# A change to a kernel

A Trainium2 kernel in raw Bass. Each change is traced through the code before it is run; then its result is given, and at the end why.

## The inputs

From the reference program:

~~~python
D_MODEL = 1024
BATCH = 1
SEQ = 512
DEPTH = 1
DEC_BATCH = 8
DEC_SEQ = 1
PAST_LEN = 2048
PAGE_SIZE = 128
HEAD_DIM = 64
D_MIX = D_MODEL
GROUP_W = D_MIX // 4
C_CONV = GROUP_W
H_NSA = GROUP_W // HEAD_DIM
H_MOBA = GROUP_W // HEAD_DIM
C_POOL = GROUP_W
CONV_W = 31
L_CMP = 32
CMP_STRIDE = 16
L_SEL = 64
N_SEL = 16
WINDOW = 512
MOBA_BLOCK = 256
MOBA_TOPK = 3
POOL_WINDOWS = (2, 4, 8, 16)
POOL_GROUPS = len(POOL_WINDOWS)
POOL_GW = C_POOL // POOL_GROUPS
POOL_MAX = max(POOL_WINDOWS)
D_FF = 4 * D_MODEL
ALPHA = (2 * DEPTH) ** 0.25
BETA = (8 * DEPTH) ** -0.25
LN_EPS = 1e-5
Q_CHUNK = 64
WIN_QBLOCK = 128
ATTN_SCALE = HEAD_DIM ** -0.5
N_CONV_IN = 2 * C_CONV
N_NSA_Q = H_NSA * HEAD_DIM
N_NSA_KV = 6 * HEAD_DIM
N_NSA_G = 3 * H_NSA
N_MOBA_IN = 3 * H_MOBA * HEAD_DIM
N_POOL_IN = C_POOL
N_IN = N_CONV_IN + N_NSA_Q + N_NSA_KV + N_NSA_G + N_MOBA_IN + N_POOL_IN
IN_SPLITS = tuple(int(s) for s in np.cumsum([N_CONV_IN, N_NSA_Q, N_NSA_KV, N_NSA_G, N_MOBA_IN]))
~~~

The reference program's inputs, by name, type and shape:

~~~text
x_prompt: float32 [1, 512, 1024]
x_sample: float32 [8, 1, 1024]
cache_moba_kv: float32 [1, 160, 128, 2, 4, 64]
cache_nsa_kv: float32 [1, 160, 128, 4, 64]
state_nsa_win: float32 [1, 8, 512, 2, 64]
state_conv: float32 [1, 8, 30, 256]
state_pool: float32 [1, 8, 15, 256]
page_table: int32 [8, 16]
w_in: float32 [1, 1024, 2188]
conv_dw: float32 [1, 31, 256]
conv_dw_b: float32 [1, 256]
conv_ln_g: float32 [1, 256]
conv_ln_b: float32 [1, 256]
conv_pw: float32 [1, 256, 256]
nsa_cmp_pos: float32 [1, 2, 32, 64]
nsa_cmp_w1: float32 [1, 2, 2048, 64]
nsa_cmp_w2: float32 [1, 2, 64, 64]
pool_w: float32 [1, 4, 64, 64]
pool_scale: float32 [1, 256]
w_out: float32 [1, 1024, 1024]
ln1_g: float32 [1, 1024]
ln1_b: float32 [1, 1024]
w_up: float32 [1, 1024, 4096]
w_down: float32 [1, 4096, 1024]
ln2_g: float32 [1, 1024]
ln2_b: float32 [1, 1024]
~~~

## The kernel

This version passes the check below. Parts that the changes do not touch are left out, as marked.

~~~python
import concourse.bass as bass
from concourse import mybir
from contextlib import ExitStack
import numpy as np
F32 = mybir.dt.float32
F32R = mybir.dt.float32r
I32 = mybir.dt.int32
ALU = mybir.AluOpType
ACT = mybir.ActivationFunctionType
AX = mybir.AxisListType
P = 128
D = 1024
KT = D // P
T, B = 512, 8
NT = T + B
HALF = NT // 2
H, HD = 4, 64
PAGE, PAGES = 128, 16
NPOOL = 160
NCHUNK = 128
NCMP = NCHUNK - 1
NCMP_P = T // 16 - 1
NSELB = 33
CW = 31
# ... lines 25 to 28 left out
NG = 4
# ... lines 30 to 40 stand in the diff
for _kind, _g in (("up", 0), ("up", 1), ("down", 0), ("up", 2), ("down", 1), ("up", 3), ("down", 2), ("down", 3)):
# ... lines 42 to 46 left out
C_ID, C_CAUS, C_CMPM, C_COVER, C_DELTA, C_HM, C_INVC, C_INVW = 0, 128, 256, 380, 413, 421, 425, 457
NCONST = 459
# ... lines 49 to 51 left out
UNITS = [(_k, _h, _i) for _i in range(QT) for _h in range(H) for _k in ("cmp", "sel", "win")]
UNITS += [("moba", _h, _i) for _i in range(QT) for _h in range(H)]
NU = len(UNITS)
# ... lines 55 to 57 left out
FIRST = [u == 0 or GROUP[u] != GROUP[u - 1] for u in range(NU)]
# ... lines 59 to 66 stand in the diff
    tl += [("xsplit", k) for k in range(KT)]
    tl += [("split", 0)]
    def panel(i, mid=()):
# ... lines 70 to 74 left out
        out.append(("mm", i))
# ... lines 76 to 96 stand in the diff
            tl.append(("cmpp", 0))
            pending = [("kv", 0)]
        if i == 2:
            tl.append(("qn", 0))
        if 3 <= i < 11:
# ... lines 102 to 142 stand in the diff
        tl += panel(i)
# ... lines 144 to 149 left out
ACC = []
for _s in TL:
# ... lines 152 to 155 left out
    if _s[0] == "cpw":
        ACC += [("cpw", 0), ("cpw", 1)]
# ... lines 158 to 163 stand in the diff
    if kind == "mm":
# ... lines 165 to 168 left out
def nread(key):
    r = reader(key)
    return sum(reader(k) == r for k in ACC[:ACC_NO[key] + 1])
# ... lines 172 to 186 stand in the diff
    return USES[bank].index(step)
def build(nc, a, o):
    ctx = ExitStack()
    with ctx:
        def sem(name):
            return ctx.enter_context(nc.semaphore(name))
        at = [16512]
        def place(name, shape, dt=F32, offset=None):
            size = 4
            for s in shape[1:]:
                size *= s
            if offset is None:
                offset = at[0]
                at[0] += (size + 31) // 32 * 32
            return nc.alloc_sbuf_tensor_at(name, shape, dt, offset=offset)
        o_xres = at[0]
        xres = place("xres", [P, KT, NT])
        o_op = at[0]
# ... lines 205 to 211 left out
        zT = place("zT", [P, NSLOT, NT])
        o_a = at[0]
# ... lines 214 to 220 left out
        PT = place("PT", [P, 2, T], F32, o_a + 16384 + 4096)
# ... lines 222 to 228 stand in the diff
        relu = place("relu", [P, 2, NT], F32, o_after_hid)
# ... lines 230 to 232 left out
        zc = place("zc", [P, 2, CW - 1 + T], F32, o_m)
        sc = place("sc", [P, 2, B, CW], F32, o_m + 4352)
        yc = place("yc", [P, 2, NT], F32, o_m + 6336)
        pa = place("pa", [P, T], F32, o_m + 10496)
# ... lines 237 to 243 stand in the diff
        zs = place("zs", [B, 12, P])
        cst = place("cst", [P, NCONST])
# ... lines 246 to 248 left out
        QM = place("QM", [P, 2, B, 32])
        vc = place("vc", [P, B, HD])
# ... lines 251 to 269 stand in the diff
        Pm = place("Pm", [P, 2, P], F32, o_z)
        o_g = o_z + S_CG * NT * 4
# ... lines 272 to 282 stand in the diff
        nmW, lW = st[:, 128:136], st[:, 136:144]
        nmM, gM, lM = st[:, 144:176], st[:, 176:208], st[:, 208:240]
        nmC, lC = st[:, 240:242], st[:, 242:244]
        g0 = st[:, 244:246]
        ident = cst[:, C_ID:C_ID + P]
        stats = ([nmS[:, :, p] for p in range(8)] + [lS[:, :, p] for p in range(8)],
                 [nmW, lW] + [nmM.rearrange("p (b s) -> p s b", s=4)[:, k, :] for k in range(4)]
                 + [gM.rearrange("p (b s) -> p s b", s=4)[:, k, :] for k in range(4)],
                 [lM.rearrange("p (b s) -> p s b", s=4)[:, k, :] for k in range(4)])
# ... lines 292 to 298 stand in the diff
        def bank_read(eng, k, step):
            eng.wait_ge(bfree[k], nth(k, step) + 1)
        raw_in = [sem(f"raw_in{i}") for i in range(NRAW)]
        x_in, small_in, w1_in, ids_in = sem("x_in"), sem("small_in"), sem("w1_in"), sem("ids_in")
# ... lines 303 to 309 stand in the diff
        const_done = sem("const_done")
        vch, ach, pch, vtap, vln = sem("vector_chain"), sem("scalar_chain"), sem("gpsimd_chain"), sem("tap_done"), sem("ln_scaled")
        xc_done, cmp_mm, cmp_t1, cmp_u, cmp_th, hid_done, kv_mm, kc_done = (
            sem("xc_done"), sem("cmp_mm"), sem("cmp_t1"), sem("cmp_u"), sem("cmp_th"), sem("hid_done"), sem("kv_mm"), sem("kc_done"))
        qn_done, qm_done = sem("qn_done"), sem("qm_done")
        ssel_mm, ssel_sub, ssel_exp = sem("ssel_mm"), sem("ssel_sub"), sem("ssel_exp")
        glu_done, conv_done = sem("glu_done"), sem("conv_done")
        zr_mm, zr_done, zc_mm, vn_done, gate_t, gate_done = sem("zr_mm"), sem("zr_done"), sem("zc_mm"), sem("vn_done"), sem("gate_t"), sem("gate_done")
# ... lines 318 to 320 left out
        pool_d, pool_mm, pool_done = sem("pool_d"), sem("pool_mm"), sem("pool_done")
        cm_mm, cd_done, csq_done, cv_mm, cstd, cn_done, cth, cact, cpw_mm, cpw_done = (
            sem("cm_mm"), sem("cd_done"), sem("csq_done"), sem("cv_mm"), sem("cstd"), sem("cn_done"), sem("cth"),
            sem("cact"), sem("cpw_mm"), sem("cpw_done"))
        bfree = [sem(f"bank_free{k}") for k in range(4)]
# ... lines 326 to 329 left out
        ms_mm, mmax, mexp, mt_mm, mpt, mp_mm, om_done = (
            sem("ms_mm"), sem("mmax"), sem("mexp"), sem("mt_mm"), sem("mpt"), sem("mp_mm"), sem("om_done"))
# ... lines 332 to 334 left out
        pscaled, st_mm, spt, spt2, spv_mm, md_done, mpv_mm, fin_o, fin_mm, fin_done = (
            sem("pscaled"), sem("st_mm"), sem("spt"), sem("spt2"), sem("spv_mm"), sem("md_done"), sem("mpv_mm"),
            sem("fin_o"), sem("fin_mm"), sem("fin_done"))
# ... lines 338 to 344 left out
        def _(sp_):
# ... lines 346 to 356 left out
            def page(b, n):
                return sp_.value_load(page_ids[0:1, b * PAGES + n:b * PAGES + n + 1], min_val=0, max_val=NPOOL - 1)
            def load_unit(q):
                b = q // 4
                for p in range(4):
                    v = page(b, q % 4 * 4 + p)
                    sp_.dma_start(moba_ring[q % 4][:, p, :],
                                  a["moba_pages"][bass.ds(v, 1)].rearrange("a p n -> (a p) n")).then_inc(moba_in[q % 4], 16)
            for kind, n, *part in TL:
# ... lines 366 to 387 left out
                elif kind == "load_post":
                    sp_.wait_ge(ssel_mm, B)
                    sp_.wait_ge(kc_done, B + 1)
                    sp_.dma_start(winK[:, :, :], a["winK"]).then_inc(win_in, 16)
# ... lines 392 to 428 stand in the diff
                        v = page(B - 1, p)
                        sp_.dma_start(selV[B - 1][:, p, :],
                                      a["selv_pages"][bass.ds(v, 1)].rearrange("a p n -> (a p) n")).then_inc(selv_in, 16)
# ... lines 432 to 434 left out
                elif kind == "ln" and n == 1:
                    for k in range(KT):
# ... lines 437 to 444 stand in the diff
        def _(pe):
# ... lines 446 to 454 stand in the diff
                key = ("mm", i)
                out = acc(key)
                if q == 0:
                    acc_wait(key)
# ... lines 459 to 539 left out
            def pv(u):
# ... lines 541 to 548 stand in the diff
                base = HD * (h % 2)
# ... lines 550 to 552 left out
                else:
                    src, off = {"sel": (0, 0), "win": (0, HD), "moba": (1 + h // 2, base)}[kind]
# ... lines 555 to 558 left out
            def bank(k, step):
# ... lines 560 to 565 stand in the diff
                    panel(n, *part)
# ... lines 567 to 580 left out
                elif kind == "zcols":
# ... lines 582 to 587 left out
                    last.then_inc(zc_mm, 1)
                    for t in range(QT):
# ... lines 590 to 608 stand in the diff
                    if 2 <= n < NU + 2:
# ... lines 610 to 645 left out
                elif kind == "ctr":
                    bank(1, step)
                    pe.wait_ge(csc_done, 1)
                    for c in range(2):
                        last = nc.tensor.transpose(psum[0:NCMP, 1, c * P:(c + 1) * P], Pc[:, c, 0:NCMP], ident)
# ... lines 651 to 662 stand in the diff
                    bank(0, step)
# ... lines 664 to 670 left out
                    last.then_inc(win_mm, 1)
# ... lines 672 to 704 stand in the diff
                    last.then_inc(stat_mm, 1)
# ... lines 706 to 714 left out
                elif kind == "spv":
# ... lines 716 to 733 left out
                    for w in range(4):
                        mm(out, PTw[:, b % 2, w, :], winV[:, b, w, :], start=False, stop=False, skip_group_check=True)
# ... lines 736 to 752 stand in the diff
                    bank(0, step)
# ... lines 754 to 763 stand in the diff
# ... lines 764 to 777 left out
        def _(act):
            fn = nc.scalar.activation
            steps = [0]
            def chain(ins):
                steps[0] += 1
                ins.then_inc(ach, 1)
                act.wait_ge(ach, steps[0])
# ... lines 785 to 787 left out
            for step in TL:
# ... lines 789 to 835 left out
                elif kind == "kv":
# ... lines 837 to 841 left out
                    else:
                        fn(kcT[:, n - 1, 0:NCMP], psum[0:HD, 5, 0:NCMP], ACT.Copy, scale=0.5)
                        fn(vc[0:NCMP, n - 1, :], psum[0:NCMP, 5, 256:256 + HD], ACT.Copy, scale=0.5).then_inc(kc_done, 1)
                elif kind == "zcols":
                    act.wait_ge(zc_mm, 1)
                    fn(gT[:, :, :], psum[:, 4, 0:QT * NGATE].rearrange("p (a b) -> p a b", a=QT), ACT.Tanh, scale=0.5).then_inc(gate_t, 1)
# ... lines 848 to 863 stand in the diff
# ... lines 864 to 869 left out
                        fn(PB[:, u % 2, 0:m], psum[:, 4 + u % 2, 0:m], ACT.Exp, bias=ps_small[:, u % 2:u % 2 + 1],
                           accum_out=ps_small[:, 4 + u % 2:5 + u % 2]).then_inc(exp_done, 1)
# ... lines 872 to 881 left out
                    if n >= 3 and LAST[n - 3]:
                        u = n - 3
                        ukind, h, i = UNITS[u]
                        base = HD * (h % 2)
                        slot = (S_MQ if ukind == "moba" else S_Q) + h // 2
                        act.wait_ge(pv_done, u + 1)
# ... lines 888 to 894 stand in the diff
# ... lines 895 to 903 left out
                elif kind == "cpw":
                    for m in range(2):
                        act.wait_ge(cpw_mm, m + 1)
                        fn(zview(zT[:, S_CA + m, :]), acc(("cpw", m))[:, :, 0:HALF], ACT.Copy, scale=0.5).then_inc(acc_read[0], 1)
                elif kind == "csc":
                    bank_read(act, 0, step)
# ... lines 910 to 941 stand in the diff
                    fn(eb[:, 2].rearrange("p h s -> p (h s)"), eb[:, 2].rearrange("p h s -> p (h s)"), ACT.Exp).then_inc(comb_exp, 1)
                elif kind == "back":
                    act.wait_ge(back_mm, 1)
                    fn(Wt[:, :, :], psum[:, 0, 0:13 * B].rearrange("p (s b) -> p s b", b=B), ACT.Copy).then_inc(bfree[0], 1)
                    fn(g0, psum[:, 1, 0:2], ACT.Copy).then_inc(bfree[1], 1)
                elif kind == "spv":
                    act.wait_ge(st_mm, n + 1)
# ... lines 949 to 957 stand in the diff
                        base = HD * (h % 2)
# ... lines 959 to 998 left out
            def chain(ins):
                steps[0] += 1
                ins.then_inc(pch, 1)
                pool.wait_ge(pch, steps[0])
# ... lines 1003 to 1051 left out
        def _(dve):
            tt, ts, stt, red = nc.vector.tensor_tensor, nc.vector.tensor_scalar, nc.vector.scalar_tensor_tensor, nc.vector.tensor_reduce
            steps = [0]
            def chain(ins):
                steps[0] += 1
                ins.then_inc(vch, 1)
                dve.wait_ge(vch, steps[0])
            def zview(ap):
                return ap.rearrange("p (a b) -> p a b", a=2)
            def spread(ap, m):
                return ap.unsqueeze(len(ap.shape)).to_broadcast(list(ap.shape) + [m])
            def spread_at(ap, axis, m):
                shape = list(ap.shape)
                return ap.unsqueeze(axis).to_broadcast(shape[:axis] + [m] + shape[axis:])
            up_no = 0
            taps = 0
            for step in TL:
# ... lines 1069 to 1220 left out
                elif kind == "win":
# ... lines 1222 to 1228 left out
                    red(lW, Pwin[:, :, :], AX.X, ALU.add).then_inc(win_l, 1)
                elif kind == "mu":
# ... lines 1231 to 1243 stand in the diff
                    dve.wait_ge(stat_mm, n + 1)
# ... lines 1245 to 1268 left out
                elif kind == "comb":
# ... lines 1270 to 1275 left out
                    tmp = WB[:, 0:2, :].rearrange("p a b -> p (a b)").rearrange("p (h d) -> p h d", h=H)
# ... lines 1277 to 1285 stand in the diff
                        nc.vector.memset(LL[:, :, at_], 1.0)
# ... lines 1287 to 1341 left out
                elif kind == "spv":
# ... lines 1343 to 1345 left out
                    for k in range(2):
# ... lines 1347 to 1351 left out
                        last.then_inc(bfree[k], 1)
# ... lines 1353 to 1370 stand in the diff
                    tt(opL[:, n, :], zT[:, MIX_SLOT[n], :], opH[:, n, :].bitcast(F32), ALU.subtract).then_inc(mixl, 1)
                elif kind == "evac" and OUT0 <= n < FF0:
                    dve.wait_ge(mm_done, n + 1)
# ... lines 1374 to 1423 left out
        for s, base in ((S_MQ, 0), (S_MK, 256), (S_MV, 512)):
# ... lines 1425 to 1430 left out
    for kind, g, n in FFN:
# ... lines 1432 to 1441 left out
    win = x["state_nsa_win"][0]
# ... lines 1443 to 1449 left out
    def put(at, v, rows=slice(0, P)):
# ... lines 1451 to 1466 left out
        lo = HD * (g % 2)
        put(V_PO + g // 2 * P + lo, x["pool_w"][0, g], slice(lo, lo + HD))
    cst = np.zeros((P, NCONST), np.float32)
# ... lines 1470 to 1473 left out
        last = 16 * np.arange(NCMP_P) + 31
# ... lines 1475 to 1525 left out
~~~

## The check

Each version is built for the chip and then run in the instruction-level simulator with its race detector on. The run must end, and the outputs must be finite and agree with the reference within bounds. A version can fail by a data race, a semaphore race, a deadlock, NaN or inf, wrong values, a read of memory that it has not written, or a refusal by the build. The simulator fills memory that was never written with NaN and refuses most reads of bytes that still belong to an earlier tile.

## Change 1, to the kernel above

~~~diff
--- before.py
+++ after.py
@@ -30,11 +30,12 @@
 QT = T // P
 S_CMP, S_Q, S_KSEL, S_KWIN, S_V, S_GATE, S_CA, S_CG, S_PO, S_MQ, S_MK, S_MV = 0, 1, 3, 4, 5, 6, 7, 9, 11, 13, 15, 17
 NSLOT = 19
-PANEL_SLOT = [S_CMP, S_Q, S_Q + 1, S_CA, S_CA + 1, S_CG, S_CG + 1, S_GATE, S_KSEL, S_V, S_PO, S_PO + 1,
-              S_MQ, S_MQ + 1, S_MK, S_MK + 1, S_MV, S_MV + 1]
+PANEL_SLOT = [S_CMP, S_Q, S_Q + 1, S_CA, S_CA + 1, S_CG, S_CG + 1, S_PO, S_PO + 1, S_MQ, S_MQ + 1,
+              S_GATE, S_KSEL, S_V, S_MK, S_MK + 1, S_MV, S_MV + 1]
 N_IN_PANELS = len(PANEL_SLOT)
 GATE_PANEL = PANEL_SLOT.index(S_GATE)
 NGATE = 12
+ROW_SLOTS = [(S_GATE, S_KSEL, S_V, S_KWIN), (S_Q, S_Q + 1, S_MQ, S_MQ + 1), (S_MK, S_MK + 1, S_MV, S_MV + 1)]
 MIX_SLOT = [S_CA, S_CA + 1, S_Q, S_Q + 1, S_MQ, S_MQ + 1, S_PO, S_PO + 1]
 OUT0 = N_IN_PANELS
 FFN = []
@@ -59,8 +60,8 @@
 LAST = [u == NU - 1 or GROUP[u] != GROUP[u + 1] for u in range(NU)]
 MU = B * 4
 LAG = 3
-ATT_PANEL = 12
-PER_PANEL = 4
+ATT_PANEL = 14
+PER_PANEL = 5
 TAPS = [(k, t) for k in range(CW) for t in range(2)]
 def timeline():
     tl = [("load_panel", 0), ("load_x", 0), ("load_panel", 1), ("load_small", 0), ("load_panel", 2), ("load_nsa", 0)]
@@ -76,21 +77,35 @@
         out += list(mid)
         out.append(("evac", i))
         return out
-    def pieces(i, lo, hi, mid=()):
+    def spread(first, n, extras):
+        out = []
+        for q in range(n):
+            out.append(("att", first + q))
+            out += extras[q * len(extras) // n:(q + 1) * len(extras) // n]
+        return out
+    def pieces(i, first, n, extras):
         out = [s for s in panel(i) if s[0] not in ("mm", "evac")]
-        n = hi - lo
-        for q in range(n):
-            out += [("mm", i, q, n), ("att", lo + q)]
-        return out + list(mid) + [("evac", i)]
-    first_tap, last_tap = 7, 15
-    per = -(-len(TAPS) // (last_tap - first_tap + 1))
+        q = 0
+        for s in spread(first, n, extras):
+            if s[0] == "att":
+                out.append(("mm", i, q, n))
+                q += 1
+            out.append(s)
+        return out + [("evac", i)]
+    taps = [int(len(TAPS) * f) for f in (0, 0.22, 0.44, 0.66, 0.88, 1)]
     pending = []
     att = 0
+    extras = {14: [("ctr", 0), ("zrow", 0), ("zrow", 1), ("cimp", 0)],
+              15: [("mu", 1), ("mu", 2), ("mu", 3)],
+              16: [("mu", 4), ("mu", 5), ("mu", 6), ("mu", 7)],
+              17: [("mu", 8), ("mu", 9), ("mu", 10), ("mu", 11)]}
     for i in range(N_IN_PANELS):
         if i >= ATT_PANEL:
-            tl += pieces(i, att, att + PER_PANEL)
+            tl += pieces(i, att, PER_PANEL, extras[i])
             att += PER_PANEL
         else:
+            if i == 13:
+                pending += [("csc", 0), ("win", 0)]
             tl += panel(i, pending)
         pending = [("kv", i - 3 + 1)] if 3 <= i < 11 else []
         if i == 0:
@@ -102,41 +117,32 @@
             tl.append(("nsa", i - 3))
             if i < 10:
                 tl.append(("load_nsa", i - 2))
-        if i == PANEL_SLOT.index(S_CG + 1):
+        if i == 6:
             tl.append(("glu", 0))
-        if first_tap <= i <= last_tap:
-            tl.append(("taps", (per * (i - first_tap), min(per * (i - first_tap + 1), len(TAPS)))))
-        if i == PANEL_SLOT.index(S_PO + 1):
-            tl += [("out_p", 0), ("pdiff", 0)]
-        if i == ATT_PANEL - 1:
-            tl += [("load_post", 0), ("zcols", 0)]
+        if 7 <= i < 12:
+            tl.append(("taps", (taps[i - 7], taps[i - 6])))
+        if i == 8:
+            tl += [("out_early", 0), ("pdiff", 0)]
+        if i == 10:
+            tl += [("pool", 0), ("pdiff", 1), ("qm", 0)]
+        if i == 11:
+            tl += [("load_post", 0)]
+        if i == 12:
+            tl += [("pool", 1), ("cmean", 0), ("out_conv", 0)]
         if i == 13:
-            tl.append(("qm", 0))
-        if i in (13, 15):
-            tl.append(("pool", (i - 13) // 2))
-        if i == 13:
-            tl.append(("pdiff", 1))
-        if i == 16:
-            tl.append(("cmean", 0))
-        if i == 17:
-            tl.append(("cvar", 0))
+            tl += [("cvar", 0), ("zcols", 0), ("mu", 0)]
+        if i == 14:
+            tl += [("cpw", 0), ("load_lo", 0)]
     tl += [("out_z", 0)]
-    tl += [("att", att), ("att", att + 1), ("cpw", 0)]
-    att += 2
-    side = [("zrow", 0), ("vrow", 0), ("csc", 0), ("mu", 0), ("ctr", 0), ("mu", 1), ("cimp", 0), ("mu", 2), ("win", 0)]
-    side += [("mu", u) for u in range(3, MU + 2)]
+    side = [("zrow", 2), ("vrow", 0), ("vrow", 1)]
+    for u in range(12, MU + 2):
+        side += [("mu", u), ("selv", u - 12)]
+    side += [("selv", k) for k in range(MU + 2 - 12, 4 * (B - 1))]
     side += [("stat", k) for k in range(3)] + [("comb", 0), ("back", 0)]
     for b in range(B):
         side += [("spv", b)] + ([("load_panel", OUT0 + b)] if b < NRAW else [])
     side += [("split", OUT0), ("mpv", 0), ("fin", 0)]
-    n = len(side)
-    done = 0
-    for u in range(att, NU + LAG):
-        tl.append(("att", u))
-        want = (u - att + 1) * n // (NU + LAG - att)
-        tl += side[done:want]
-        done = want
-    tl += side[done:]
+    tl += spread(att, NU + LAG - att, side)
     tl += [("load_x", 1)]
     tl += [("msplit", k) for k in range(KT)]
     for i in range(OUT0, FF0):
@@ -158,6 +164,8 @@
     if _s[0] == "ln":
         ACC += [("lnm", _s[1]), ("lnv", _s[1])]
 NACC1 = ACC.index(("mm", OUT0))
+NACC0 = ACC.index(("mm", 13))
+PAIR = [1 if NACC0 <= n < NACC1 else n % 2 for n in range(len(ACC))]
 ACC_NO = {k: n for n, k in enumerate(ACC)}
 def reader(key):
     kind, n = key
@@ -172,15 +180,17 @@
 USES = [[], [], [], []]
 for _s in [s for s in TL if s[0] in ("zrow", "vrow", "csc", "ctr", "cimp", "win", "mu", "stat", "back", "spv", "mpv", "fin")]:
     _k, _n = _s
-    _banks = {"zrow": (0, 1, 2), "vrow": (3, 0), "csc": (0,), "ctr": (1,), "cimp": (0, 2), "win": (0, 1), "back": (0, 1), "fin": (0, 1)}.get(_k, ())
+    _banks = {"csc": (0,), "ctr": (1,), "cimp": (0, 1), "win": (0, 1), "back": (0, 1), "fin": (0, 1)}.get(_k, ())
+    if _k in ("zrow", "vrow"):
+        _banks = (_n % 2,)
     if _k == "mu":
-        _banks = ((_n % 2,) if _n < MU else ()) + ((2,) if 1 <= _n <= MU else ()) + ((3,) if _n >= 2 else ())
+        _banks = ((0,) if _n < MU else ()) + ((1,) if _n >= 1 else ())
     if _k == "stat":
         _banks = ((0, 1, 2, 3), (0, 1, 2), (0,))[_n]
     if _k == "spv":
         _banks = (0, 1, 2)
     if _k == "mpv":
-        _banks = (2,)
+        _banks = (1, 2)
     for _b in _banks:
         USES[_b].append(_s)
 def nth(bank, step):
@@ -222,7 +232,7 @@
         moba_hi = place("moba_hi", [P, 2, 4, 512], F32, o_a + 24576)
         moba_ring = [moba_hi[:, 0], moba_hi[:, 1], moba_lo[:, 0], moba_lo[:, 1]]
         selV = [place(f"selV{b}", [P, PAGES, HD], F32, o_raw + b * PAGES * HD * 4 if b < B - 1 else o_a + 24576) for b in range(B)]
-        WB = place("WB", [B, 13, P], F32, o_a)
+        WB = place("WB", [B, 13, P], F32, o_op)
         hidH = [place(f"hidH{g}", [P, KT, NT], F32R, o_z + g * 2 * KT * NT * 4) for g in range(2)]
         hidL = [place(f"hidL{g}", [P, KT, NT], F32R, o_z + (2 * g + 1) * KT * NT * 4) for g in range(2)]
         o_after_hid = o_z + 4 * KT * NT * 4
@@ -237,7 +247,7 @@
         pb = place("pb", [P, NT], F32, o_m + 12544)
         sp = place("sp", [P, 2, B, 16], F32, o_m + 14624)
         Psel = place("Psel", [P, B, 512], F32, o_xres)
-        OM = place("OM", [P, MU, 256], F32, o_op)
+        OM = place("OM", [P, MU, HD], F32, o_a)
         kcT = place("kcT", [HD, B, P])
         Pwin = place("Pwin", [P, B, P], F32, at[0] - 4096)
         Vn = place("Vn", [P, 3, QT, P])
@@ -251,19 +261,21 @@
         kcp = place("kcp", [P, 32])
         vcp = place("vcp", [P, HD])
         xc = place("xc", [P, 16, 34], F32, o_a + 16384 + 12288)
+        o_hu = at[0]
         hu = place("hu", [P, 3, P])
+        own = place("own", [P, 256], F32, o_hu)
         bias = place("bias", [P, 1])
         gT = place("gT", [P, QT, NGATE])
         Pc = place("Pc", [P, 2, P])
         PcT = place("PcT", [P, 2, P])
         PTm2 = place("PTm2", [P, 2, P], F32, o_z + 1024)
-        PTs = place("PTs", [P, 2, 2, 8, H], F32, o_a + 7584)
+        PTs = place("PTs", [P, 2, 2, 8, H], F32, o_op + 8192)
         PTw = place("PTw", [P, 2, 4, H])
         st = place("st", [P, 256])
         ps_small = place("ps_small", [P, 32])
         mean1024 = place("mean1024", [P, P])
         mean256 = place("mean256", [P, P])
-        zeros = place("zeros", [P, P], F32, o_a + 2560)
+        zeros = place("zeros", [P, P], F32, o_op + 6656)
         onesc = place("onesc", [P, 2])
         epsc = onesc[:, 1:2]
         onesc = onesc[:, 0:1]
@@ -272,11 +284,12 @@
         gdiag = place("gdiag", [B, B, 32], F32, o_g)
         wnew = place("wnew", [B, 3, B, H], F32, o_g + 1024)
         eb = place("eb", [B, 3, H, 55], F32, o_g + 1408)
-        Wd = place("Wd", [P, B, 4, H], F32, o_a + 6656)
-        Wt = place("Wt", [P, 13, B], F32, o_a + 7168)
+        Wd = place("Wd", [P, B, 4, H], F32, o_op + 7168)
+        Wt = place("Wt", [P, 13, B], F32, o_op + 7680)
         oc = place("oc", [P, 2, HD])
-        On = place("On", [P, 2, HD], F32, o_a + 2048)
-        Om = place("Om", [P, 2, 256], F32, o_a)
+        On = place("On", [P, 2, HD], F32, o_op + 10240)
+        Om = place("Om", [P, 2, HD], F32, o_op + 10752)
+        newV = place("newV", [P, 2, 256], F32, o_op + 11264)
         sm = place("sm", [B, 376])
         page_ids = place("page_ids", [1, B * PAGES], I32)
         nmS, lS = st[:, 0:64].rearrange("p (b s) -> p b s", b=B), st[:, 64:128].rearrange("p (b s) -> p b s", b=B)
@@ -292,7 +305,7 @@
         assert at[0] <= 229344, at[0]
         psum = ctx.enter_context(nc.psum_tensor("psum", [P, 8, 512], F32))
         def acc(key):
-            p = ACC_NO[key] % 2
+            p = PAIR[ACC_NO[key]]
             return psum[:, 2 * p:2 * p + 2, :]
         def read(eng, key):
             eng.wait_ge(acc_read[reader(key)], nread(key))
@@ -303,7 +316,8 @@
         nsa_in = [sem(f"nsa_in{i}") for i in range(2)]
         moba_in = [sem(f"moba_in{i}") for i in range(4)]
         win_in, selv_in, state_in = sem("win_in"), sem("selv_in"), sem("state_in")
-        out_state, out_z, out_y, out_p, out_rows = sem("out_state"), sem("out_z"), sem("out_y"), sem("out_p"), sem("out_rows")
+        out_state, out_z, out_y, out_early, out_conv, out_rows = (
+            sem("out_state"), sem("out_z"), sem("out_y"), sem("out_early"), sem("out_conv"), sem("out_rows"))
         xh_done, xl_done = sem("xh_done"), sem("xl_done")
         h_done, l_done, mm_done = sem("h_done"), sem("l_done"), sem("mm_done")
         acc_read = [sem("acc_read_by_scalar"), sem("acc_read_by_vector")]
@@ -392,37 +406,43 @@
                     sp_.dma_start(winV[:, :, :, :], a["winV"]).then_inc(win_in, 16)
                     load_unit(0)
                     load_unit(1)
-                elif kind == "out_p":
+                elif kind == "out_early":
                     read(sp_, ("mm", PANEL_SLOT.index(S_PO + 1)))
-                    sp_.dma_start(o["pool_prompt"], zT[:, S_PO:S_PO + 2, T - 15:T]).then_inc(out_p, 16)
+                    sp_.dma_start(o["z_cmp"], zT[:, S_CMP, :]).then_inc(out_early, 16)
+                    sp_.dma_start(o["pool_prompt"], zT[:, S_PO:S_PO + 2, T - 15:T]).then_inc(out_early, 16)
+                elif kind == "out_conv":
+                    sp_.wait_ge(glu_done, 2)
+                    sp_.dma_start(o["conv_prompt"], zc[:, :, T:T + CW - 1]).then_inc(out_conv, 16)
+                    sp_.dma_start(o["conv_sample"], sc[:, :, :, 1:CW]).then_inc(out_conv, 16)
+                    sp_.wait_ge(pool_d, 1)
+                    sp_.dma_start(o["pool_sample"], sp[:, :, :, 1:16]).then_inc(out_conv, 16)
+                elif kind == "load_lo":
+                    sp_.wait_ge(conv_done, 1)
+                    sp_.wait_ge(cpw_mm, 2)
+                    sp_.wait_ge(pool_mm, 2)
+                    sp_.wait_ge(out_conv, 16 * 3)
+                    load_unit(2)
+                    load_unit(3)
                 elif kind == "out_z":
                     read(sp_, ("mm", N_IN_PANELS - 1))
-                    sp_.dma_start(o["z_cmp"], zT[:, S_CMP, :]).then_inc(out_z, 16)
                     sp_.dma_start(o["z_ksel"], zT[0:HD, S_KSEL, :]).then_inc(out_z, 16)
                     sp_.dma_start(o["z_kwin"], zT[0:HD, S_KWIN, :]).then_inc(out_z, 16)
                     sp_.dma_start(o["z_v"], zT[:, S_V, :]).then_inc(out_z, 16)
                     sp_.dma_start(o["z_moba"], zT[:, S_MK:S_MK + 4, :]).then_inc(out_z, 16)
-                    sp_.wait_ge(glu_done, 2)
-                    sp_.dma_start(o["conv_prompt"], zc[:, :, T:T + CW - 1]).then_inc(out_z, 16)
-                    sp_.dma_start(o["conv_sample"], sc[:, :, :, 1:CW]).then_inc(out_z, 16)
-                    sp_.wait_ge(pool_d, 1)
-                    sp_.dma_start(o["pool_sample"], sp[:, :, :, 1:16]).then_inc(out_z, 16)
-                elif kind == "zrow":
-                    sp_.wait_ge(conv_done, 1)
-                    sp_.wait_ge(cpw_mm, 2)
-                    sp_.wait_ge(pool_mm, 2)
-                    sp_.wait_ge(out_z, 16 * 8)
-                    load_unit(2)
+                elif kind == "zrow" and n == 0:
                     bank_read(sp_, 0, ("zrow", 0))
-                    bank_read(sp_, 2, ("zrow", 0))
                     sp_.dma_start(o["win_sample"][:, T - 1, 0:HD], zs[:, 3, 0:HD]).then_inc(out_rows, 16)
                     sp_.dma_start(o["win_sample"][:, T - 1, HD:P], zs[:, 2, HD:P]).then_inc(out_rows, 16)
-                elif kind == "mu" and n < MU:
-                    u = n
-                    if u + 3 < MU:
-                        if u + 3 >= 4:
-                            sp_.wait_ge(mp_mm, u)
-                        load_unit(u + 3)
+                elif kind == "mu" and 4 <= n + 3 < MU:
+                    sp_.wait_ge(mp_mm, n)
+                    load_unit(n + 3)
+                elif kind == "selv" and n % 3 < 2:
+                    if n == 0:
+                        sp_.wait_ge(mm_done, N_IN_PANELS)
+                    for p in range(4 * n, 4 * n + 4):
+                        v = page(p // PAGES, p % PAGES)
+                        sp_.dma_start(selV[p // PAGES][:, p % PAGES, :],
+                                      a["selv_pages"][bass.ds(v, 1)].rearrange("a p n -> (a p) n")).then_inc(selv_in, 16)
                 elif kind == "stat" and n == 0:
                     sp_.wait_ge(mp_mm, MU - 3)
                     for p in range(PAGES):
@@ -437,8 +457,9 @@
                         sp_.wait_ge(ln_n, KT + k + 1)
                         sp_.dma_start(o["y"][:, k, :], xres[:, k, :]).then_inc(out_y, 16)
             sp_.wait_ge(out_state, 16)
-            sp_.wait_ge(out_z, 16 * 8)
-            sp_.wait_ge(out_p, 16)
+            sp_.wait_ge(out_z, 16 * 4)
+            sp_.wait_ge(out_early, 32)
+            sp_.wait_ge(out_conv, 48)
             sp_.wait_ge(out_rows, 32)
             sp_.wait_ge(out_y, 16 * KT)
         @block.tensor
@@ -446,9 +467,10 @@
             mm = nc.tensor.matmul
             def acc_wait(key):
                 n = ACC_NO[key]
-                if n >= 2:
-                    read(pe, ACC[n - 2])
-                if n in (NACC1, NACC1 + 1):
+                last = [m for m in range(n) if PAIR[m] == PAIR[n]]
+                if last:
+                    read(pe, ACC[last[-1]])
+                if n >= NACC1 and n < NACC1 + 2:
                     for k in range(4):
                         pe.wait_ge(bfree[k], len(USES[k]))
             def panel(i, q=0, parts=1):
@@ -541,8 +563,7 @@
                 kind, h, i = UNITS[u]
                 pe.wait_ge(pt_done, u + 1)
                 if kind == "moba":
-                    bank_read(pe, 3, ("vrow", 0))
-                    bank_read(pe, 0, ("vrow", 0))
+                    bank_read(pe, h // 2, ("vrow", h // 2))
                 g = GROUP[u]
                 if FIRST[u] and g >= 2:
                     pe.wait_ge(o_done, g - 1)
@@ -560,6 +581,8 @@
                 n = nth(k, step)
                 if n:
                     pe.wait_ge(bfree[k], n)
+                else:
+                    read(pe, ACC[max(m for m in range(NACC1) if PAIR[m] == k // 2)])
             for step in TL:
                 kind, n, *part = step
                 if kind == "mm":
@@ -590,19 +613,18 @@
                         last = nc.tensor.transpose(psum[:, 5, t * P:(t + 1) * P], zT[:, S_V, t * P:(t + 1) * P], ident)
                     last.then_inc(zc_mm, 1)
                 elif kind == "zrow":
-                    read(pe, ACC[NACC1 - 1])
-                    read(pe, ACC[NACC1 - 2])
-                    for j, slot in enumerate((S_GATE, S_KSEL, S_V, S_KWIN, S_Q, S_Q + 1, S_MQ, S_MQ + 1, S_MK, S_MK + 1, S_MV, S_MV + 1)):
-                        m = NGATE if j == 0 else P
-                        last = nc.tensor.transpose(psum[0:B, j // 4, j % 4 * P:j % 4 * P + m], zT[0:m, slot, T:NT], ident[0:m, 0:m])
+                    bank(n % 2, step)
+                    read(pe, ("mm", max(PANEL_SLOT.index(s - (s == S_KWIN)) for s in ROW_SLOTS[n])))
+                    for j, slot in enumerate(ROW_SLOTS[n]):
+                        m = NGATE if slot == S_GATE else P
+                        last = nc.tensor.transpose(psum[0:B, n % 2, j * P:j * P + m], zT[0:m, slot, T:NT], ident[0:m, 0:m])
                     last.then_inc(zr_mm, 1)
                 elif kind == "vrow":
-                    for src, slot in ((1, S_MV), (2, S_MV + 1)):
-                        bk = (3, 0)[src - 1]
-                        bank(bk, step)
-                        for t in range(QT):
-                            last = nc.tensor.transpose(psum[:, bk, t * P:(t + 1) * P], zT[:, slot, t * P:(t + 1) * P], ident)
-                        last.then_inc(zc_mm, 1)
+                    bank(n % 2, step)
+                    read(pe, ("mm", PANEL_SLOT.index(S_MV + n)))
+                    for t in range(QT):
+                        last = nc.tensor.transpose(psum[:, n % 2, t * P:(t + 1) * P], zT[:, S_MV + n, t * P:(t + 1) * P], ident)
+                    last.then_inc(zc_mm, 1)
                 elif kind == "att":
                     if n < NU:
                         qk(n)
@@ -651,12 +673,12 @@
                     last.then_inc(ctr_mm, 1)
                 elif kind == "cimp":
                     bank(0, step)
-                    bank(2, step)
+                    bank(1, step)
                     pe.wait_ge(ctr_done, 1)
                     mm(psum[0:B, 0, 0:NSELB], ps_small[0:NCMP, 16:16 + B], cst[0:NCMP, C_COVER:C_COVER + NSELB], start=True, stop=True)
                     for b in range(B):
                         c, j = b // 4, b % 4
-                        last = mm(psum[32 * j:32 * j + 32, 2, c * HD:(c + 1) * HD], PcT[0:NCMP, c, 32 * j:32 * j + 32],
+                        last = mm(psum[32 * j:32 * j + 32, 1, c * HD:(c + 1) * HD], PcT[0:NCMP, c, 32 * j:32 * j + 32],
                                   vc[0:NCMP, b, :], start=True, stop=True, skip_group_check=True)
                     last.then_inc(cimp_mm, 1)
                 elif kind == "win":
@@ -672,33 +694,31 @@
                 elif kind == "mu":
                     u = n
                     if u < MU:
-                        bank(u % 2, step)
+                        bank(0, step)
                         pe.wait_ge(moba_in[u % 4], 64 * (u // 4 + 1))
                         if u == 0:
                             pe.wait_ge(qm_done, 1)
                         for hp in range(2):
                             for j in range(4):
-                                last = mm(psum[32 * j:32 * j + 32, u % 2, 0:P], QM[:, hp, u // 4, :],
+                                last = mm(psum[32 * j:32 * j + 32, 0, 0:P], QM[:, hp, u // 4, :],
                                           moba_ring[u % 4][:, j, hp * P:(hp + 1) * P], start=(hp == 0), stop=(hp == 1),
                                           skip_group_check=True)
                         last.then_inc(ms_mm, 1)
-                    if 1 <= u <= MU:
-                        bank(2, step)
-                        bank_read(pe, (u - 1) % 2, ("mu", u - 1))
-                        nc.tensor.transpose(psum[:, 2, 0:P], Pm[:, (u - 1) % 2, :], ident).then_inc(mt_mm, 1)
+                    if u >= 1:
+                        bank(1, step)
                     if u >= 2:
                         v = u - 2
-                        bank(3, step)
-                        bank_read(pe, 2, ("mu", v + 1))
                         for j in range(4):
-                            last = mm(psum[32 * j:32 * j + 32, 3, 0:256], PTm2[:, v % 2, 32 * j:32 * j + 32],
+                            last = mm(psum[32 * j:32 * j + 32, 1, P:P + 256], PTm2[:, v % 2, 32 * j:32 * j + 32],
                                       moba_ring[v % 4][:, j, 256:512], start=True, stop=True, skip_group_check=True)
                         last.then_inc(mp_mm, 1)
+                    if 1 <= u <= MU:
+                        bank_read(pe, 0, ("mu", u - 1))
+                        nc.tensor.transpose(psum[:, 1, 0:P], Pm[:, (u - 1) % 2, :], ident).then_inc(mt_mm, 1)
                 elif kind == "stat":
                     for k in ((0, 1, 2, 3), (0, 1, 2), (0,))[n]:
                         bank(k, step)
                     if n == 0:
-                        pe.wait_ge(bfree[3], MU)
                         pe.wait_ge(win_l, 1)
                     for s, src in enumerate(stats[n]):
                         last = nc.tensor.transpose(psum[0:B, s // 4, s % 4 * P:(s % 4 + 1) * P], src, ident)
@@ -736,17 +756,19 @@
                     mm(out, wnew[:, 0, b, :], zs[:, 2, 0:HD], start=False, stop=False, skip_group_check=True)
                     mm(out, wnew[:, 2, b, :], zs[:, 2, HD:P], start=False, stop=(b == B - 1), skip_group_check=True).then_inc(spv_mm, 1)
                 elif kind == "mpv":
+                    bank(1, step)
                     bank(2, step)
                     pe.wait_ge(md_done, 1)
-                    mm(psum[:, 2, :], zeros[:, :], OM[:, 0:2, :], start=True, stop=False, skip_group_check=True)
+                    mm(psum[:, 2, 0:P], zeros[:, :], ident, start=True, stop=False, skip_group_check=True)
                     for pos in range(4):
                         for b in range(B):
                             c, j = b // 4, b % 4
-                            mm(psum[32 * j:32 * j + H, 2, c * 256:(c + 1) * 256], Wd[:, b, pos, :], OM[:, b * 4 + pos, :],
-                               start=False, stop=False, skip_group_check=True)
+                            mm(psum[32 * j:32 * j + H, 2, c * HD:(c + 1) * HD], Wd[:, b, pos, :], OM[:, b * 4 + pos, :],
+                               start=False, stop=(pos == 3 and b == B - 1), skip_group_check=True)
+                    mm(psum[:, 1, :], zeros[:, :], OM[:, 0:8, :], start=True, stop=False, skip_group_check=True)
                     for b in range(B):
                         c, j = b // 4, b % 4
-                        last = mm(psum[32 * j:32 * j + H, 2, c * 256:(c + 1) * 256], wnew[:, 1, b, :], zs[:, 10:12, :],
+                        last = mm(psum[32 * j:32 * j + H, 1, c * 256:(c + 1) * 256], wnew[:, 1, b, :], zs[:, 10:12, :],
                                   start=False, stop=(b == B - 1), skip_group_check=True)
                     last.then_inc(mpv_mm, 1)
                 elif kind == "fin":
@@ -754,10 +776,9 @@
                     bank(1, step)
                     pe.wait_ge(fin_o, 1)
                     bank_read(pe, 2, ("mpv", 0))
-                    for c in range(2):
-                        nc.tensor.transpose(psum[0:HD, 0, c * P:(c + 1) * P], On[:, c, :], ident)
-                        for hp in range(2):
-                            last = nc.tensor.transpose(psum[:, 1, (c * 2 + hp) * P:(c * 2 + hp + 1) * P], Om[:, c, hp * P:(hp + 1) * P], ident)
+                    for k, src in ((0, On), (1, Om)):
+                        for c in range(2):
+                            last = nc.tensor.transpose(psum[0:HD, k, c * P:(c + 1) * P], src[:, c, :], ident)
                     last.then_inc(fin_mm, 1)
                 elif kind == "ln":
                     read(pe, ("mm", FF0 - 1 if n == 0 else N_PANELS - 1))
@@ -848,16 +869,23 @@
                     act.wait_ge(zc_mm, 2)
                     fn(Vn[:, 0, :, :], psum[:, 5, :].rearrange("p (a b) -> p a b", a=QT), ACT.Copy).then_inc(vn_done, 1)
                 elif kind == "zrow":
-                    act.wait_ge(zr_mm, 1)
-                    fn(zs[:, 0, 0:NGATE], psum[0:B, 0, 0:NGATE], ACT.Copy).then_inc(zr_done, 1)
-                    fn(zs[:, 1:4, :], psum[0:B, 0, P:512].rearrange("p (a b) -> p a b", a=3), ACT.Copy).then_inc(bfree[0], 1)
-                    for j in (1, 2):
-                        fn(zs[:, 4 * j:4 * j + 4, :], psum[0:B, j, :].rearrange("p (a b) -> p a b", a=4), ACT.Copy).then_inc(bfree[j], 1)
+                    act.wait_ge(zr_mm, n + 1)
+                    if n == 0:
+                        fn(zs[:, 0, 0:NGATE], psum[0:B, 0, 0:NGATE], ACT.Copy)
+                        fn(zs[:, 1:4, :], psum[0:B, 0, P:512].rearrange("p (a b) -> p a b", a=3), ACT.Copy).then_inc(bfree[0], 1)
+                    else:
+                        fn(zs[:, 4 * n:4 * n + 4, :], psum[0:B, n % 2, :].rearrange("p (a b) -> p a b", a=4), ACT.Copy).then_inc(bfree[n % 2], 1)
                 elif kind == "vrow":
-                    for src in (1, 2):
-                        act.wait_ge(zc_mm, src + 2)
-                        bk = (3, 0)[src - 1]
-                        fn(Vn[:, src, :, :], psum[:, bk, :].rearrange("p (a b) -> p a b", a=QT), ACT.Copy).then_inc(bfree[bk], 1)
+                    act.wait_ge(zc_mm, n + 3)
+                    fn(Vn[:, n + 1, :, :], psum[:, n % 2, :].rearrange("p (a b) -> p a b", a=QT), ACT.Copy).then_inc(bfree[n % 2], 1)
+                elif kind == "selv" and n % 3 == 2:
+                    if n == 2:
+                        act.wait_ge(ids_in, 16)
+                        act.wait_ge(mm_done, N_IN_PANELS)
+                    for p in range(n * 4, n * 4 + 4):
+                        v = act.value_load(page_ids[0:1, p:p + 1], min_val=0, max_val=NPOOL - 1)
+                        act.dma_start(selV[p // PAGES][:, p % PAGES, :],
+                                      a["selv_pages"][bass.ds(v, 1)].rearrange("a p n -> (a p) n")).then_inc(selv_in, 16)
                 elif kind == "att":
                     if n < NU:
                         u = n
@@ -888,7 +916,7 @@
                         fn(zT[base:base + HD, slot, i * P:(i + 1) * P], psum[base:base + HD, 7, 0:P], ACT.Copy).then_inc(o_done, 1)
                 elif kind == "pool":
                     act.wait_ge(pool_mm, n + 1)
-                    act.wait_ge(out_p, 16)
+                    act.wait_ge(out_early, 32)
                     fn(zview(zT[:, S_PO + n, :]), acc(step)[:, :, 0:HALF], ACT.Copy, scale=vec[:, V_PS + n:V_PS + n + 1]).then_inc(acc_read[0], 1)
                 elif kind == "cmean":
                     read(act, step)
@@ -910,32 +938,21 @@
                     fn(Pc[:, :, 0:NCMP], Pc[:, :, 0:NCMP], ACT.Exp).then_inc(csc_exp, 1)
                 elif kind == "cimp":
                     act.wait_ge(cimp_mm, 1)
-                    fn(oc[:, :, :], psum[:, 2, 0:P].rearrange("p (a b) -> p a b", a=2), ACT.Copy).then_inc(bfree[2], 1)
+                    fn(oc[:, :, :], psum[:, 1, 0:P].rearrange("p (a b) -> p a b", a=2), ACT.Copy).then_inc(bfree[1], 1)
                 elif kind == "win":
                     bank_read(act, 0, step)
                     bank_read(act, 1, step)
                     fn(Pwin[:, :, :], Pwin[:, :, :], ACT.Exp).then_inc(win_exp, 1)
                 elif kind == "mu":
                     u = n
-                    if u < MU - 4:
-                        if n == 0:
-                            act.wait_ge(ids_in, 16)
-                            act.wait_ge(mm_done, N_IN_PANELS)
-                        for p in range(n * 4, n * 4 + 4):
-                            v = act.value_load(page_ids[0:1, p:p + 1], min_val=0, max_val=NPOOL - 1)
-                            act.dma_start(selV[p // PAGES][:, p % PAGES, :],
-                                          a["selv_pages"][bass.ds(v, 1)].rearrange("a p n -> (a p) n")).then_inc(selv_in, 16)
                     if u < MU:
                         act.wait_ge(mmax, u + 1)
                         if u == 0:
-                            act.wait_ge(out_z, 16 * 8)
+                            act.wait_ge(out_early, 32)
                         if u >= 2:
                             act.wait_ge(mt_mm, u - 1)
-                        fn(Pm[:, u % 2, :], psum[:, u % 2, 0:P], ACT.Exp, bias=nmM[:, u:u + 1],
-                           accum_out=lM[:, u:u + 1]).then_inc(bfree[u % 2], 1)
-                    if u >= 2:
-                        act.wait_ge(mp_mm, u - 1)
-                        fn(OM[:, u - 2, :], psum[:, 3, 0:256], ACT.Copy).then_inc(bfree[3], 1)
+                        fn(Pm[:, u % 2, :], psum[:, 0, 0:P], ACT.Exp, bias=nmM[:, u:u + 1],
+                           accum_out=lM[:, u:u + 1]).then_inc(bfree[0], 1)
                 elif kind == "comb":
                     act.wait_ge(comb_sub, 1)
                     fn(sm[:, 0:NGATE], zs[:, 0, 0:NGATE], ACT.Tanh, scale=0.5)
@@ -949,9 +966,6 @@
                     if n >= 2:
                         act.wait_ge(spv_mm, n - 1)
                     fn(PTw[:, n % 2, :, :], psum[:, 2, 0:P].rearrange("p (j h) -> p j h", j=4)[:, :, 0:H], ACT.Copy).then_inc(bfree[2], 1)
-                elif kind == "mpv":
-                    act.wait_ge(mpv_mm, 1)
-                    fn(Om[:, :, :], psum[:, 2, :].rearrange("p (c x) -> p c x", c=2), ACT.Copy).then_inc(bfree[2], 1)
                 elif kind == "fin":
                     act.wait_ge(fin_mm, 1)
                     for h in range(H):
@@ -1231,13 +1245,22 @@
                     u = n
                     if u < MU:
                         dve.wait_ge(ms_mm, u + 1)
-                        red(nmM[:, u:u + 1], psum[:, u % 2, 0:P], AX.X, ALU.max, negate=True)
-                        red(gM[:, u:u + 1], psum[:, u % 2, 0:P], AX.X, ALU.add).then_inc(mmax, 1)
+                        red(nmM[:, u:u + 1], psum[:, 0, 0:P], AX.X, ALU.max, negate=True)
+                        red(gM[:, u:u + 1], psum[:, 0, 0:P], AX.X, ALU.add).then_inc(mmax, 1)
                     if 1 <= u <= MU:
                         dve.wait_ge(mt_mm, u)
-                        if u >= 3:
-                            dve.wait_ge(mp_mm, u - 2)
-                        nc.vector.tensor_copy(PTm2[:, (u - 1) % 2, :], psum[:, 2, 0:P]).then_inc(bfree[2], 1)
+                        last = nc.vector.tensor_copy(PTm2[:, (u - 1) % 2, :], psum[:, 1, 0:P])
+                        if u == 1:
+                            last.then_inc(bfree[1], 1)
+                    if u >= 2:
+                        dve.wait_ge(mp_mm, u - 1)
+                        if u == 2:
+                            dve.wait_ge(conv_done, 1)
+                        tt(own[:, :].rearrange("p (h d) -> p h d", h=H), psum[:, 1, P:P + 256].rearrange("p (h d) -> p h d", h=H),
+                           spread(cst[:, C_HM:C_HM + H], HD), ALU.mult).then_inc(bfree[1], 1)
+                        bank_read(dve, 1, step)
+                        red(OM[:, u - 2, :], own[:, :].rearrange("p (h d) -> p d h", h=H), AX.X, ALU.add).then_inc(om_done, 1)
+                        dve.wait_ge(om_done, u - 1)
                 elif kind == "stat":
                     NM, LL = eb[:, 0], eb[:, 1]
                     G4 = sm[:, 176:240].rearrange("p (h s) -> p h s", h=H)
@@ -1277,9 +1300,8 @@
                     q = zs[:, 4:6, :].rearrange("p a b -> p (a b)").rearrange("p (h d) -> p h d", h=H)
                     mq = zs[:, 6:8, :].rearrange("p a b -> p (a b)").rearrange("p (h d) -> p h d", h=H)
                     mk = zs[:, 8:10, :].rearrange("p a b -> p (a b)").rearrange("p (h d) -> p h d", h=H)
-                    bank_read(dve, 0, ("zrow", 0))
-                    bank_read(dve, 1, ("zrow", 0))
-                    bank_read(dve, 2, ("zrow", 0))
+                    bank_read(dve, 0, ("zrow", 2))
+                    bank_read(dve, 1, ("zrow", 1))
                     for x, k, at_ in ((q, spread_at(zs[:, 1, 0:HD], 1, H), 32), (mq, mk, 49), (q, spread_at(zs[:, 3, 0:HD], 1, H), 54)):
                         chain(tt(tmp, x, k, ALU.mult))
                         chain(red(NM[:, :, at_], tmp, AX.X, ALU.add, negate=True))
@@ -1353,18 +1375,22 @@
                 elif kind == "mpv":
                     dve.wait_ge(spv_mm, B)
                     bank_read(dve, 1, ("back", 0))
-                    bank_read(dve, 2, ("cimp", 0))
+                    bank_read(dve, 1, ("cimp", 0))
                     for c in range(2):
                         last = stt(On[:, c, :], oc[:, c, :], g0[:, c:c + 1], psum[:, 3, c * HD:(c + 1) * HD], ALU.mult, ALU.add)
                     last.then_inc(fin_o, 1)
+                    dve.wait_ge(mpv_mm, 1)
+                    tt(newV[:, :, :].rearrange("p c (h d) -> p c h d", h=H), psum[:, 1, :].rearrange("p (c h d) -> p c h d", c=2, h=H),
+                       spread_at(spread(cst[:, C_HM:C_HM + H], HD), 1, 2), ALU.mult).then_inc(bfree[1], 1)
+                    bank_read(dve, 1, step)
+                    chain(red(Om[:, :, :], newV[:, :, :].rearrange("p c (h d) -> p c d h", h=H), AX.X, ALU.add))
+                    tt(Om[:, :, :], Om[:, :, :], psum[:, 2, 0:P].rearrange("p (c d) -> p c d", c=2), ALU.add).then_inc(bfree[2], 1)
                 elif kind == "fin":
                     dve.wait_ge(fin_mm, 1)
-                    v = psum[:, 1, :].rearrange("p (c e x) -> p c e x", c=2, e=2)
                     for h in range(H):
                         base = HD * (h % 2)
-                        last = nc.vector.tensor_copy(
-                            zT[base:base + HD, S_MQ + h // 2, T:NT].rearrange("p (c j) -> p c j", c=2),
-                            v[base:base + HD, :, h // 2, :].rearrange("p c (j x) -> p c j x", x=32)[:, :, :, h])
+                        last = nc.vector.tensor_copy(zT[base:base + HD, S_MQ + h // 2, T:NT],
+                                                     psum[0:HD, 1, 0:256].rearrange("p (b x) -> p b x", x=32)[:, :, h])
                     last.then_inc(bfree[1], 1)
                 elif kind == "msplit":
                     dve.wait_ge(mixh, n + 1)
~~~

### Trace

1. Hunks in order.
- `PANEL_SLOT` is reordered: pool 7-8, MQ 9-10, gate 11, KSEL 12, V 13, MK 14-15, MV 16-17. `ROW_SLOTS` is new.
- `ATT_PANEL` becomes 14, `PER_PANEL` 5; the timeline pulls csc, win, ctr, cimp, zrow 0-1 and mu 0-11 in among the panels.
- `PAIR` puts every accumulator from ("mm",13) up to `NACC1` on banks 2-3.
- `USES`: mu on banks 0 and 1, cimp 0 and 1, zrow/vrow `n % 2`, mpv 1 and 2.
- SBUF: `WB`, `PTs`, `zeros`, `Wd`, `Wt`, `On`, `Om`, `newV` go to `o_op`; `OM` shrinks and goes to `o_a`; `own` overlays `hu`.
- Sync queue: out_early, out_conv, load_lo, selv; `out_z` counts 4 DMAs.
- PE: `acc_wait`, `bank` (new first-use read), zrow, vrow, cimp, mu, mpv, fin.
- ACT: zrow drops the `zr_done` increment; selv with `n % 3 == 2`; the mu and mpv copies go.
- DVE: head-masked reduce into `OM` and `Om`; comb waits; fin copy.

2. Bank orders, from the timeline.
- Bank 0: csc, win, mu0, zrow0, cimp, mu1..mu11, zrow2, vrow0, mu12..mu31, stat0-2, back, spv0-7, fin.
- Bank 1: win, ctr, zrow1, cimp, mu1..mu11, vrow1, mu12..mu33, stat0-1, back, spv, mpv, fin.
- Bank 2: stat0, stat1, spv0-7, mpv. Bank 3: stat0.
Every user must raise `bfree[k]` once. Mu on bank 1 raises it from the copy at u=1 and from the `own` multiply at u≥2, once per step. Mpv raises `bfree[1]` and `bfree[2]` once each. Before each use PE's `bank` waits for `nth`, so increments from ACT and DVE arrive in list order.

3. Does the first use of banks 0-1 follow the last accumulator there? `read(pe, ACC[max(m ... PAIR[m] == k // 2)])` waits for the last pair-0 accumulator. ACC before ("mm",13) holds mm0..mm12, pool0, pool1 and perhaps cmean, all earlier in the timeline than csc. If the last entry, by parity, sits on pair 1, the previous one is taken; its evacuation also precedes csc. For stat0 on banks 2-3 the read covers mm17. `acc_wait` chains each pair-1 entry to its predecessor: mm13, cvar, mm14, cpw0, cpw1, mm15. Each reader comes earlier in the timeline than its waiter, or, for cpw0 and cpw1, earlier within the same step, so no cycle forms.

4. Mu on PE, bank 1. At u=1, `bank(1)` waits for cimp's ACT copy, and the transpose of `Pm[0]` follows `bank_read(pe, 0, ("mu", 0))`. At u=2, `bank(1)` waits for DVE's u=1 copy, which is the write of `PTm2[0]` that the matmuls read. The matmuls write columns 128:384, then the transpose writes 0:128. DVE at u=2 waits `mt_mm` 2 before touching the bank. The Trainium skill, "TensorE: Matmul & The Clock Gate", states that matmuls complete in program order, so the matmuls are finished. The copy into `PTm2[(u-1)%2]` overwrites what PE read at step u-1, which precedes that transpose. At u=33 there is no transpose; `mp_mm` 32 guards the read.

5. Does PE at u+1 see the `PTm2` copy of step u≥2? That copy carries no increment; `bfree[1]` comes from the later multiply on the same engine. Bank 1's release depends on the same ordering. The passing code relies on last-instruction increments on DVE (`last.then_inc(fin_o, 1)`, the two reductions before `mmax`), and the two instructions touch disjoint SBUF. The increment is engine-attached on an in-order queue, so the edge holds.

6. `own` and `OM`. The multiply is followed by `bank_read(dve, 1, step)`, then the reduce, then `wait_ge(om_done, u - 1)`, which orders read-after-write and the next overwrite: u=2 gives 1, u=33 gives 32. `own` is 1024 bytes within `hu`'s 1536. `hu` serves, among others, the nsa steps (panels 3-10); mu0 waits on `ms_mm`, which PE issues after kv8, itself behind `hid_done` by name. `OM` is 8192 bytes at `o_a`. If `o_m` lies in that region, `zc`, `sc` and part of `yc` (to 10496) are covered by its bytes; the definition of `o_m` and `moba_lo` is left out.

7. If `OM` overlays `zc`, does the `conv_prompt` DMA finish first? DVE at u=2 waits `conv_done` but not `out_conv`. The DMA reads `zc` bytes 2048.. and `sc` from 4352. `OM[:, v]` covers bytes 256v..256v+256. `load_lo` waits `out_conv` 48 before `load_unit(2)`; PE's mu2 waits `moba_in[2]`, and `mp_mm` 1 follows on PE in that step. So every `OM` write follows out_conv, `cpw_mm` 2 and `pool_mm` 2. The overlay is ordered.

8. MoBA ring. Units 0-1 load at load_post, 2-3 at load_lo, and unit n+3 at mu n after `mp_mm` n. `mp_mm` n arrives at PE step n+1 (v=n-1, the slot being refilled). PE step n+1 needs unit n+1, issued at sync step n-2 or earlier. At n=1 the sync order is mu0 (no action), load_lo, mu1. PE mu2 needs unit 2 from load_lo, whose `cpw_mm` 2 precedes it in the timeline. Last load: n=28, unit 31.

9. `Pm` and `PTm2` at `o_z` overlay slot `S_CMP`. ACT's first write waits `out_early` 32, which covers `z_cmp`; the `PTm2` write follows through `mt_mm`. `out_early` has two DMAs and every wait is the full 32.

10. Selv. The side list gives k=0..21 beside mu12..33, then 22..27: 28 steps, pages 0..111, split between sync and ACT. Both first waits are `mm_done` 18. The total of DMAs on `selv_in` is unchanged. ACT's first selv (n=2) comes after evac17.

11. `zr_done`. Its only printed increment is removed. Its declaration stays, as do unused `mexp` and `mpt`. Printed readers of `zs` use `bank_read`. Whether an unprinted line waits on it is not shown; such a wait would hang.

12. Zrow. Zrow0 reads panels up to 13, zrow1 up to 10, zrow2 up to 17. Zrow1 reads sample columns `T:NT` of the Q slots; attention output writes `i*P` columns below T, so these are disjoint. Comb's wait on zrow2 covers zrow0 on bank 0.

13. Buffers at `o_op`. The old `OM` lived there, written after all panels. `WB` is first written in comb, after stat. `newV` ends at 13312, and no two overlap (0-6656, 6656, 7168, 7680-8096, 8192-8704, 10240, 10752, 11264). The writer of `zeros` is left out; a memset before the last panel would collide with the operand region.

14. Mpv. The zero matmul on bank 2 covers columns 0:128, matching `c*HD`. Bank 1's covers 512 columns using finite `OM[:, 0:8]`. Each DVE instruction has at most one PSUM input. In fin, DVE copies 64 partitions from PSUM 0:64 to `base`; bank 0 is released to PE by `bank_read(pe, 2, ("mpv", 0))` for `Om`. The summed mask `C_HM` picks each row's head, and the layout `(b x)` with b=4c+j matches.

15. `csc` and `win` now precede zcols. Win needs `win_in` from load_post (after panel 11), which waits `kc_done` 9; kv8 runs in panel 11's middle. `gdiag`, `wnew` and `eb` over `S_CG` are first written at stat or comb.

16. Weighing. No printed line yields a certain fault. The open points are unprinted: a waiter on `zr_done`, the `zeros` writer, and the placing of `moba_lo`. The riskiest new access is DVE's write of `OM`, which, if it lies over the conv region, is closed through `sp_.wait_ge(out_conv, 16 * 3)` and `moba_in[2]`. A pass is forecast, with a data race the likeliest alternative given the breadth of reordering.

Verdict before the run: it passes the check (chance of passing: 57 in 100).

### Result

The version passed the check.

## Why change 1 passed

A near version failed with a data race:

~~~text
PsumBankConflict: PSUM bank conflict (core 0): DVE READ(psum) and the earlier PE WRITE(psum) both use PSUM bank 1, partitions 0-31, and nothing orders them: the earlier instruction is PE instruction #1233 and engine DVE is only synchronized with PE instructions through #1232.
Prior Instruction I-6652 :  PE Matmult wait:S[bank_free0]>=6 out=[dt.float32@psum_set+512:[[4096, 128], [1, 128]]] in=[dt.float32@cst_93_set:[[459, 128], [1, 128]], dt.float32@Pm_117_set+128:[[256, 128], [1, 128]]] start_tensor_calc=True stop_tensor_calc=True is_transpose=True tile_size=(128, 128) tile_position=(0, 0)  update:S[mt_mm]++1
[cut]
~~~

From that version to this one (the hunks that bear on the fault; one other is left out):

~~~diff
--- before.py
+++ after.py
@@ -1248,19 +1248,16 @@
                         red(nmM[:, u:u + 1], psum[:, 0, 0:P], AX.X, ALU.max, negate=True)
                         red(gM[:, u:u + 1], psum[:, 0, 0:P], AX.X, ALU.add).then_inc(mmax, 1)
+                    if 1 <= u <= MU:
+                        dve.wait_ge(mt_mm, u)
+                        last = nc.vector.tensor_copy(PTm2[:, (u - 1) % 2, :], psum[:, 1, 0:P])
+                        if u == 1:
+                            last.then_inc(bfree[1], 1)
                     if u >= 2:
                         dve.wait_ge(mp_mm, u - 1)
                         if u == 2:
                             dve.wait_ge(conv_done, 1)
-                        last = tt(own[:, :].rearrange("p (h d) -> p h d", h=H), psum[:, 1, P:P + 256].rearrange("p (h d) -> p h d", h=H),
-                                  spread(cst[:, C_HM:C_HM + H], HD), ALU.mult)
-                        if u == MU + 1:
-                            last.then_inc(bfree[1], 1)
-                            bank_read(dve, 1, step)
-                        else:
-                            chain(last)
-                    if 1 <= u <= MU:
-                        dve.wait_ge(mt_mm, u)
-                        nc.vector.tensor_copy(PTm2[:, (u - 1) % 2, :], psum[:, 1, 0:P]).then_inc(bfree[1], 1)
-                    if u >= 2:
+                        tt(own[:, :].rearrange("p (h d) -> p h d", h=H), psum[:, 1, P:P + 256].rearrange("p (h d) -> p h d", h=H),
+                           spread(cst[:, C_HM:C_HM + H], HD), ALU.mult).then_inc(bfree[1], 1)
+                        bank_read(dve, 1, step)
                         red(OM[:, u - 2, :], own[:, :].rearrange("p (h d) -> p d h", h=H), AX.X, ALU.add).then_inc(om_done, 1)
                         dve.wait_ge(om_done, u - 1)
~~~

The change puts two MoBA results into PSUM bank 1 in the same `mu` step. PE writes columns `P:P + 256` with matmuls (`mp_mm`), then columns `0:P` with a transpose (`mt_mm`).

The Trainium skill page "PSUM — Partial Sum Buffer" gives the deciding rule: two engines in one bank and quadrant collide even at disjoint columns. DVE must therefore stay out of bank 1 until the transpose is complete.

`dve.wait_ge(mt_mm, u)` does this, because it stands ahead of both bank 1 reads, the `PTm2` copy and the `own` multiply. `bfree[1]` comes from the last read, and PE's `bank(1, step)` waits for it. At u=33 there is no transpose, and `mp_mm` 32 is enough.

The near version ran the multiply after `dve.wait_ge(mp_mm, u - 1)` and ahead of `dve.wait_ge(mt_mm, u)`. I-6652 is the transpose of u=2. It reads `Pm` at +128, which is slot 1. Its wait `bank_free0>=6` matches mu1, at index 5 on bank 0 after csc, win, mu0, zrow0 and cimp. DVE was synchronized only through #1232, likely the last `mp_mm` matmul, and the transpose is #1233. The DVE read is cut from the message and is likely the `own` multiply. The message and the skill page agree. A run on the chip: not run.

The trace in hindsight. Step 4 decided it: "DVE at u=2 waits `mt_mm` 2 before touching the bank". Step 16 ranked the `OM` overlay as riskiest instead.

Step 14 is false in "bank 0 is released to PE by `bank_read(pe, 2, ("mpv", 0))`". That line waits for `bfree[2]` to reach 11 and orders `Om`; `bank(0, step)` is PE's wait for bank 0.

Step 11 is false in "Printed readers of `zs` use `bank_read`": ACT's Tanh in comb and PE's `mpv` matmuls read `zs` with no `bank_read` of their own.

Steps 3, 6, 7, 11, 13 and 15 rested on left-out lines. Step 5 leaned on the passing code.

The pass settles three doubts for the simulator only: no wait hangs on `zr_done`, and neither the `zeros` writer nor the `moba_lo` placement raised a race.

To carry over. When a change packs two PE outputs into different columns of one PSUM bank and quadrant, check that the first read of that bank by another engine waits for the last PE write of the step, not only for the write of the columns it reads, or that the later PE write waits for that read.
